# A change to a kernel

A Trainium2 kernel in Tile for eight cores. Each change is traced through the code before it is run; then its result is given, and at the end why.

## The inputs

From the reference program:

~~~python
D_MODEL = 1024
BATCH = 1
SEQ = 1024
DEPTH = 1
MIX_WIDTH = D_MODEL
POOL_WIDTH = MIX_WIDTH // 2
POOL_WINDOWS = (2, 4, 8, 16)
N_POOL_GROUPS = len(POOL_WINDOWS)
POOL_GROUP_DIM = POOL_WIDTH // N_POOL_GROUPS
ATTN_WIDTH = MIX_WIDTH - POOL_WIDTH
HEAD_DIM = 64
N_Q_HEADS = ATTN_WIDTH // HEAD_DIM
N_KV_HEADS = 2
GQA_GROUP = N_Q_HEADS // N_KV_HEADS
WINDOW = 128
BLOCK = 128
N_BUCKETS = 32
MAX_EXACT = N_BUCKETS // 2
MAX_DISTANCE = 128
IN_WIDTH = POOL_WIDTH + N_Q_HEADS * HEAD_DIM + 2 * N_KV_HEADS * HEAD_DIM
D_FF = -(-(8 * D_MODEL) // (3 * 256)) * 256
EPS = 1e-6
NEG_INF = -1e30
kernel_name = "hybrid_pool_swa_sink_t5bias_block"
_drawn_inputs = setup_float32
def setup_float32(seed: int = 0) -> dict:
    key = jax.random.key(0)
    ks = jax.random.split(key, 16)
    f32 = jnp.float32
    def w(k, shape, fan_in):
        return jax.random.normal(k, shape, f32) * (fan_in ** -0.5)
    def gain(k, shape):
        return 1.0 + 0.05 * jax.random.normal(k, shape, f32)
    return {
        "x": jax.random.normal(ks[0], (BATCH, SEQ, D_MODEL), f32),
        "g_pre_mix": gain(ks[1], (DEPTH, D_MODEL)),
        "w_in": w(ks[2], (DEPTH, D_MODEL, IN_WIDTH), D_MODEL),
        "w_pool": w(ks[3], (DEPTH, N_POOL_GROUPS, POOL_GROUP_DIM, POOL_GROUP_DIM), POOL_GROUP_DIM),
        "pool_scale": 1.0 + 0.1 * jax.random.normal(ks[4], (DEPTH, POOL_WIDTH), f32),
        "rel_bias": 0.5 * jax.random.normal(ks[5], (N_BUCKETS, N_Q_HEADS), f32),
        "sinks": 0.5 * jax.random.normal(ks[6], (DEPTH, N_Q_HEADS), f32),
        "w_out": w(ks[7], (DEPTH, MIX_WIDTH, D_MODEL), MIX_WIDTH),
        "g_post_mix": gain(ks[8], (DEPTH, D_MODEL)),
        "g_pre_ffn": gain(ks[9], (DEPTH, D_MODEL)),
        "w_gate": w(ks[10], (DEPTH, D_MODEL, D_FF), D_MODEL),
        "w_up": w(ks[11], (DEPTH, D_MODEL, D_FF), D_MODEL),
        "w_down": w(ks[12], (DEPTH, D_FF, D_MODEL), D_FF),
        "g_post_ffn": gain(ks[13], (DEPTH, D_MODEL)),
    }
def setup_float32(seed=0):
    import zlib
    import numpy as np
    out = dict(_drawn_inputs(seed))
    spreads = {}
    factors = {'sinks': 8.0}
    for name, (base, spread) in spreads.items():
        noise = np.random.default_rng([zlib.crc32(name.encode()), seed]).standard_normal(out[name].shape)
        drawn = base * np.exp(spread * noise) if base else spread * noise
        out[name] = __import__('jax').numpy.asarray(drawn.astype(out[name].dtype))
    for name, factor in factors.items():
        out[name] = (out[name] * factor).astype(out[name].dtype)
    return out
def setup_inputs():
    return {k: jnp.asarray(v).astype(jnp.bfloat16) for k, v in setup_float32(0).items()}
~~~

## The kernel

This version passes the check below.

~~~python
import math
import ml_dtypes
import numpy as np
import concourse.bass as bass
import concourse.tile as tile
from concourse import mybir
from concourse.libnrt import (
    PhysicalAddress,
    get_dma_mask_from_physical,
    logical_to_physical_core_id,
)
BF = mybir.dt.bfloat16
F32 = mybir.dt.float32
ALU = mybir.AluOpType
ACTF = mybir.ActivationFunctionType
ET = mybir.EngineType
NEG = -1e30
EPS = 1e-6
NF = 11
def input_shard_spec():
    return {
        "w_gate": (None, None, "hbm"),
        "w_up": (None, None, "hbm"),
        "w_down": (None, None, "hbm"),
    }
def _bucket_onehot():
    onehot = np.zeros((32, 128), np.float32)
    for n in range(128):
        if n < 16:
            b = n
        else:
            b = min(16 + int(math.log(n / 16.0) / math.log(8.0) * 16.0), 31)
        onehot[b, 127 - n] = 1.0
    return onehot.astype(ml_dtypes.bfloat16)
def _core_table():
    p = np.arange(128)[:, None]
    n = np.arange(128)[None, :]
    t = np.full((8, 128, 2, 128), 0.0, np.float32)
    t[:, :, 0, :] = np.where(n > 127 - p, 0.0, NEG)
    t[:, :, 1, :] = np.where(n <= 127 - p, 0.0, NEG)
    t[0, :, 0, :] = NEG
    return t.astype(ml_dtypes.bfloat16)
def _band_tables():
    cur = np.zeros((8, 128, 4, 128), np.float32)
    prev = np.zeros((8, 32, 4, 128), np.float32)
    n = np.arange(128)
    for r in range(8):
        for s in range(4):
            w = (2, 4, 8, 16)[s]
            cnt = np.minimum(n + 1, w) if r == 0 else np.full(128, w)
            lag = n[None, :] - n[:, None]
            cur[r, :, s, :] = ((lag >= 0) & (lag < w)) / cnt[None, :] - (lag == 0)
            if r:
                prev[r, :, s, :] = ((lag[96:] + 128) < w) / cnt[None, :]
    return cur.astype(ml_dtypes.bfloat16), prev.astype(ml_dtypes.bfloat16)
def kernel(tc, ins, outs):
    nc = tc.nc
    out = outs[0]
    c_onehot = nc.inline_tensor(_bucket_onehot(), name="c_onehot")
    c_core = nc.inline_tensor(_core_table(), name="c_core")
    cur, prev = _band_tables()
    c_band = nc.inline_tensor(cur, name="c_band")
    c_bandp = nc.inline_tensor(prev, name="c_bandp")
    c_id = nc.inline_tensor(
        np.stack([np.eye(128), np.eye(128)[::-1]], 1).astype(ml_dtypes.bfloat16),
        name="c_id",
    )
    d_rb = nc.dram_tensor("d_rb", [256, 8], BF)
    with (
        tc.sbuf_pool(name="sb", bufs=1) as sb,
        tc.sbuf_pool(name="wk", bufs=2) as wk,
        tc.psum_pool(name="pp", bufs=8) as pp,
        tc.manual_schedule(),
    ):
        _kernel(tc, nc, ins, out, sb, wk, pp, c_onehot, c_core, c_band, c_bandp, c_id, d_rb)
def _send(tc, cc, plan, sem, acquire=None, senders=lambda r: range(8) if r == 0 else ()):
    for arm in tc.SwitchCoreId([ET.Pool], n=512):
        rank = arm.logical % 8
        base = arm.logical - rank
        for tgt, o, i in plan(rank):
            phys = logical_to_physical_core_id(base + tgt, arm.node_id_4)
            pa = PhysicalAddress.from_phys(phys)
            mask = get_dma_mask_from_physical(arm.pa.phys, phys)
            cc.remote_dma(o, i, remote_sem=sem, pid=pa.pnc, routing_id=pa.rid,
                          dma_engine_mask=mask)
        if acquire is not None:
            total = 0
            for r in senders(rank):
                ps = logical_to_physical_core_id(base + r, arm.node_id_4)
                total += bin(get_dma_mask_from_physical(ps, arm.pa.phys)).count("1")
            if total:
                cc.wait_inc(sem, total, acquire=[acquire])
def _kernel(tc, nc, ins, out, sb, wk, pp, c_onehot, c_core, c_band, c_bandp, c_id, d_rb):
    x2d = ins["x"][0]
    win = ins["w_in"][0].rearrange("(c p) n -> p c n", p=128)
    def bank(nm):
        return pp.tile([128, 512], F32, name=nm, tag="ps")
    def after(ins_, on):
        tc.add_manual_dep(
            ins_.ins, on.ins.name,
            mybir.DependencyInfo(mybir.DependencyClass.Sync, mybir.DependencyReason.DATA),
            reason="paced load")
    h2T = sb.tile([128, 2, 8, 128], BF, name="h2T")
    x2o = sb.tile([128, 2, 512], BF, name="x2o")
    rxa = sb.tile([128, 2, NF, 128], BF, name="rxa")
    rxk = sb.tile([128, 3, 128], BF, name="rxk")
    rxu = sb.tile([128, 512], BF, name="rxu")
    rxs = sb.tile([128, 2, 1], F32, name="rxs")
    gat = sb.tile([128, 2, 4, 1024], BF, name="gat")
    ids = sb.tile([128, 2, 128], BF, name="ids")
    xt = sb.tile([128, 1024], BF, name="xt")
    wkv = sb.tile([128, 8, 256], BF, name="wkv")
    wq = sb.tile([128, 8, 512], BF, name="wq")
    wu = sb.tile([128, 8, 512], BF, name="wu")
    wout = sb.tile([128, 8, 1024], BF, name="wout")
    relb = sb.tile([32, 8], BF, name="relb")
    oneh = sb.tile([32, 128], BF, name="oneh")
    gr = sb.tile([8, 128], BF, name="gr")
    gr2 = sb.tile([12, 128], BF, name="gr2")
    snk = sb.tile([128, 8], BF, name="snk")
    cm = sb.tile([128, 2, 128], BF, name="cm")
    wpl = sb.tile([128, 4, 128], BF, name="wpl")
    gpm = sb.tile([128, 1024], BF, name="gpm")
    gpf = sb.tile([128, 512], BF, name="gpf")
    wg = sb.tile([128, 8, 1408], BF, name="wg")
    wup = sb.tile([128, 8, 1408], BF, name="wup")
    wdn = sb.tile([128, 2 * NF, 512], BF, name="wdn")
    wgv = ins["w_gate"][0].rearrange("(c p) n -> p c n", p=128)
    wuv = ins["w_up"][0].rearrange("(c p) n -> p c n", p=128)
    nc.scalar.dma_start(out=wpl[:], in_=ins["w_pool"][0].rearrange("g c d -> c g d"))
    nc.scalar.dma_start(out=relb[:], in_=ins["rel_bias"][:, :])
    nc.scalar.dma_start(out=oneh[:], in_=c_onehot[:])
    nc.scalar.dma_start(out=ids[:], in_=c_id[:])
    nc.scalar.dma_start(out=gr2[0:8, :], in_=ins["g_pre_ffn"][0].rearrange("(c p) -> c p", p=128))
    nc.scalar.dma_start(out=gr2[8:12, :], in_=ins["pool_scale"][0].rearrange("(c p) -> c p", p=128))
    s_pid = nc.sync.partition_id()
    s_tp = s_pid % 2
    row0 = nc.sync.snap(s_pid * 128)
    nc.sync.dma_start(out=xt[:], in_=x2d[bass.ds(row0, 128), :])
    nc.sync.dma_start(out=wkv[:], in_=win[:, :, 1024:1280])
    t_pid = nc.tensor.partition_id()
    t_tp = t_pid % 2
    aoff = [nc.tensor.snap(t_tp * (NF * 128)), nc.tensor.snap(t_tp * (-NF * 128) + NF * 128)]
    nc.gpsimd.dma_start(out=gr[:], in_=ins["g_pre_mix"][0].rearrange("(c p) -> c p", p=128))
    p_pid = nc.gpsimd.partition_id()
    nc.gpsimd.dma_start(out=snk[:], in_=ins["sinks"][:, :].to_broadcast([128, 8]))
    nc.gpsimd.dma_start(
        out=cm[:], in_=c_core[bass.ds(p_pid, 1)].rearrange("o p s n -> (o p) s n"))
    bandc = sb.tile([128, 4, 128], BF, name="bandc")
    bandp = sb.tile([128, 4, 128], BF, name="bandp")
    nc.gpsimd.dma_start(out=bandc[:], in_=c_band[bass.ds(p_pid, 1)].rearrange("o p s n -> (o p) s n"))
    nc.gpsimd.dma_start(
        out=bandp[96:128, :, :], in_=c_bandp[bass.ds(p_pid, 1)].rearrange("o p s n -> (o p) s n"))
    mhalf = sb.tile([128, 1], F32, name="mhalf")
    nc.vector.memset(mhalf[:], -0.5)
    ident, anti = ids[:, 0, :], ids[:, 1, :]
    warm = sb.tile([128, 1], F32, name="warm")
    nc.scalar.activation(warm[:], mhalf[:], ACTF.Exp)
    rps = bank("rps")
    wz = sb.tile([128, 512], BF, name="wz")
    nc.vector.memset(wz[:], 0.0)
    def warm_pe(n):
        wps = bank("wps")
        for _ in range(n):
            nc.tensor.matmul(wps[:], lhsT=wz[:, 0:128], rhs=wz[:], start=True, stop=True)
    warm_pe(3)
    nc.tensor.matmul(rps[:, 0:8], lhsT=oneh[:], rhs=relb[:], start=True, stop=True)
    rb = sb.tile([128, 8], BF, name="rb")
    nc.vector.tensor_copy(rb[:], rps[:, 0:8])
    last = []
    circ = sb.tile([128, 128, 8], BF, name="circ")
    bias1 = sb.tile([128, 8, 2, 128], BF, name="bias1")
    def load(o, i):
        d = nc.sync.dma_start(out=o, in_=i)
        if len(last) >= 3:
            after(d, last[-3])
        last.append(d)
        return d
    for j in range(2):
        nc.sync.dma_start(out=d_rb[128 * j:128 * j + 128, :], in_=rb[:])
    load(wq[:, :, 0:256], win[:, :, 512:768])
    nc.sync.dma_start(out=circ[:], in_=bass.AP(d_rb[:].tensor, 0, [[8, 128], [1, 1024]]))
    load(wu[:, 0:4, 0:256], win[:, 0:4, 0:256])
    wo = ins["w_out"][0]
    def loads1(dep):
        after(load(wu[:, 4:8, 0:256], win[:, 4:8, 0:256]), dep)
        load(wu[:, :, 256:512], win[:, :, 256:512])
        load(wq[:, :, 256:512], win[:, :, 768:1024])
        wo_load(2)
    def wo_load(j):
        return load(wout[:, 2 * j:2 * j + 2, :], wo[256 * j:256 * j + 256, :].rearrange("(c p) n -> p c n", p=128))
    def loads1b(dep):
        after(wo_load(0), dep)
        wo_load(1)
        wo_load(3)
        loads2()
    def loads2():
        load(gpm[:], ins["g_post_mix"][:, :].to_broadcast([128, 1024]))
        ffn_cols = [(a, a + 256 if a < 1280 else 1408) for a in range(0, 1408, 256)]
        ffn_pieces = []
        for a, b in ffn_cols:
            ffn_pieces += [(wg[:, :, a:b], wgv[:, :, a:b]), (wup[:, :, a:b], wuv[:, :, a:b])]
        for p in ffn_pieces:
            load(*p)
        for half in range(2):
            for a in range(0, NF, 4):
                b = min(a + 4, NF)
                r = (s_tp * 1408 if half == 0 else s_tp * -1408 + 1408) + a * 128
                load(wdn[:, half * NF + a:half * NF + b, :],
                     ins["w_down"][0][bass.ds(r, (b - a) * 128), :].rearrange("(c p) n -> p c n", p=128))
        load(gpf[:], ins["g_post_ffn"][:, bass.ds(s_tp * 512, 512)].to_broadcast([128, 512]))
    gkf = sb.tile([128, 20], F32, name="gkf")
    nsnk = sb.tile([128, 8], F32, name="nsnk")
    def rstd_of(early, late, nm):
        e = wk.tile([128, 1], F32, name=f"e_{nm}", tag="e_rstd", bufs=4)
        r = wk.tile([128, 1], F32, name=f"r_{nm}", tag="r_rstd", bufs=4)
        nc.gpsimd.tensor_scalar_add(e[:], early, EPS)
        nc.gpsimd.tensor_tensor(e[:], late, e[:], ALU.add)
        nc.gpsimd.tensor_tensor(r[:], e[:], mhalf[:], ALU.pow)
        return r
    def sumsq(ap, n, nm, eng="act"):
        junk = wk.tile([128, n], BF, name=f"j_{nm}", tag=f"junk_{eng}{n}")
        ms = wk.tile([128, 1], F32, name=f"ms_{nm}", tag="ms", bufs=8)
        if eng == "act":
            nc.scalar.activation(junk[:], ap, ACTF.Square, scale=1.0 / 32.0, accum_out=ms[:])
        else:
            nc.vector.scalar_tensor_tensor(junk[:], ap, 1.0 / 1024.0, ap, ALU.mult, ALU.mult,
                                           accum_out=ms[:])
        return ms
    def xsq():
        return [sumsq(xt[:, 0:512], 512, "xa"), sumsq(xt[:, 512:1024], 512, "xb", "dve")]
    def mkdiag(r, nm):
        diag = wk.tile([128, 128], BF, name=f"dg_{nm}", tag="diag")
        nc.vector.tensor_scalar_mul(diag[:], ident, r[:])
        return diag
    TPB = ((0, 1), (2, 3, 7), (4, 5, 6))
    def tp_pe(src, diag, nm):
        res = [bank(f"tp_{nm}{i}") for i in range(3)]
        for b, cs in enumerate(TPB):
            for j, c in enumerate(cs):
                nc.tensor.matmul(res[b][:, j * 128:(j + 1) * 128],
                                 lhsT=src[:, c * 128:(c + 1) * 128], rhs=diag[:],
                                 start=True, stop=True)
        return res
    def tp_ev(res, gsel, dst):
        for b in (0, 2):
            lo, n = TPB[b][0], len(TPB[b])
            nc.vector.tensor_tensor(
                dst[:, lo:lo + n, :], res[b][:, 0:n * 128].rearrange("p (c n) -> p c n", c=n),
                gkf[:, 8 * gsel + lo:8 * gsel + lo + n].unsqueeze(2).to_broadcast([128, n, 128]), ALU.mult)
        for j, c in enumerate(TPB[1]):
            nc.scalar.activation(dst[:, c, :], res[1][:, j * 128:(j + 1) * 128],
                                 ACTF.Copy, scale=gkf[:, 8 * gsel + c:8 * gsel + c + 1])
    hT = sb.tile([128, 8, 128], BF, name="hT")
    kvo = sb.tile([128, 3, 128], BF, name="kvo")
    qT = sb.tile([128, 4, 128], BF, name="qT")
    uN = sb.tile([128, 512], BF, name="uN")
    mixT = sb.tile([128, 8, 128], BF, name="mixT")
    def proj_q(v):
        qps = bank(f"qps{v}")
        for j in range(2):
            c = 2 * v + j
            for k in range(8):
                nc.tensor.matmul(qps[:, j * 128:(j + 1) * 128],
                                 lhsT=wq[:, k, c * 128:(c + 1) * 128],
                                 rhs=hT[:, k, :], start=(k == 0), stop=(k == 7))
        nc.scalar.activation(qT[:, 2 * v:2 * v + 2, :],
                             qps[:, 0:256].rearrange("p (a n) -> p a n", a=2), ACTF.Copy, scale=0.125)
    def proj_kv():
        kps, vps = bank("kps"), bank("vps")
        for k in range(8):
            nc.tensor.matmul(kps[:, 0:128], lhsT=wkv[:, k, 0:128], rhs=hT[:, k, :],
                             start=(k == 0), stop=(k == 7))
        for k in range(8):
            nc.tensor.matmul(vps[:, 0:128], lhsT=hT[:, k, :], rhs=wkv[:, k, 128:256],
                             start=(k == 0), stop=(k == 7))
        nc.scalar.copy(kvo[:, 0, :], kps[:, 0:128])
        nc.scalar.copy(kvo[64:128, 1, :], kps[0:64, 0:128])
        e = nc.scalar.copy(kvo[0:64, 1, :], kps[64:128, 0:128])
        nc.vector.tensor_copy(kvo[:, 2, :], vps[:, 0:128])
        _send(tc, cc, lambda r: [((r + 1) % 8, rxk[:], kvo[:])], cc.sems[8])
        return e
    def halo_wait(sem, dst):
        _send(tc, cc, lambda r: [], sem, acquire=dst, senders=lambda r: ((r - 1) % 8,))
    def proj_u(ups, j):
        for k in range(8):
            nc.tensor.matmul(ups[:, j * 256:(j + 1) * 256], lhsT=hT[:, k, :],
                             rhs=wu[:, k, j * 256:(j + 1) * 256], start=(k == 0), stop=(k == 7))
    def u_ev(ups, eng):
        e = eng(uN[:], ups[:])
        _send(tc, cc, lambda r: [((r + 1) % 8, rxu[96:128, :], uN[96:128, :])], cc.sems[12])
        return e
    def band_mm():
        bp = bank("bp")
        for s in range(4):
            nc.tensor.matmul(bp[:, s * 128:(s + 1) * 128], lhsT=rxu[96:128, s * 128:(s + 1) * 128],
                             rhs=bandp[96:128, s, :], start=True, stop=False)
            nc.tensor.matmul(bp[:, s * 128:(s + 1) * 128], lhsT=uN[:, s * 128:(s + 1) * 128],
                             rhs=bandc[:, s, :], start=False, stop=True)
        dT = wk.tile([128, 4, 128], BF, name="dT", tag="dT")
        nc.vector.tensor_copy(dT[:], bp[:].rearrange("p (s n) -> p s n", s=4))
        return dT
    def sc_args(i):
        kv, par = i // 2, i % 2
        return kv, par, slice(par * 64, (par + 1) * 64), kv ^ par
    def scores_own(i):
        kv, par, ps, ab = sc_args(i)
        res = bank(f"sps{i}")
        h0 = 4 * kv + par
        nc.tensor.matmul(res[:].rearrange("p (a n) -> p a n", a=2), lhsT=anti,
                         rhs=bias1[:, h0:h0 + 3:2, :, :].rearrange("p a k n -> p a (k n)"),
                         start=True, stop=False)
        for hp in range(2):
            nc.tensor.matmul(res[:, hp * 256 + 128:(hp + 1) * 256], lhsT=qT[ps, 2 * kv + hp, :],
                             rhs=kvo[ps, ab, :], start=False, stop=False)
        return res
    def scores_halo(i, res):
        kv, par, ps, ab = sc_args(i)
        for hp in range(2):
            nc.tensor.matmul(res[:, hp * 256:hp * 256 + 128], lhsT=qT[ps, 2 * kv + hp, :],
                             rhs=rxk[ps, ab, :], start=False, stop=(hp == 1))
    nsv = nsnk[:].rearrange("p (v h a) -> p v a h", h=2, a=2)
    class SM:
        pass
    def sm_new():
        o = SM()
        o.P = sb.tile([128, 8, 256], BF, name="P")
        o.m = sb.tile([128, 4, 2], F32, name="m")
        o.nm = sb.tile([128, 4, 2], F32, name="nm")
        o.es = sb.tile([128, 4, 2], F32, name="es")
        o.rs = sb.tile([128, 4, 2], F32, name="rs")
        o.PT = sb.tile([128, 4, 2, 2, 128], BF, name="PT")
        o.S = [None] * 4
        return o
    def sm_max(o, i):
        sl = o.S[i][:].rearrange("p (a n) -> p a n", a=2)
        sk = nsv[:, i // 2, i % 2, :]
        nc.vector.reduce_max(o.m[:, i, :], sl, axis=mybir.AxisListType.X)
        nc.vector.scalar_tensor_tensor(o.nm[:, i, :], o.m[:, i, :], -1.0, sk, ALU.mult, ALU.min)
        nc.gpsimd.tensor_sub(o.es[:, i, :], o.nm[:, i, :], sk)
    def sm_exp(o, i):
        for hp in range(2):
            nc.scalar.activation(o.P[:, 2 * i + hp, :], o.S[i][:, hp * 256:(hp + 1) * 256],
                                 ACTF.Exp, bias=o.nm[:, i, hp:hp + 1],
                                 accum_out=o.rs[:, i, hp:hp + 1])
        if i % 2:
            nc.scalar.activation(o.es[:, i - 1:i + 1, :], o.es[:, i - 1:i + 1, :], ACTF.Exp)
    def sm_fin(o, kv):
        rs = o.rs[:, 2 * kv:2 * kv + 2, :]
        nc.vector.tensor_add(rs, rs, o.es[:, 2 * kv:2 * kv + 2, :])
        nc.vector.reciprocal(rs, rs)
    def attn_pt(o, i, eng):
        pt = pp.tile([128, 2, 2, 128], BF, name=f"ptp{i}", tag="ps")
        for hp in range(2):
            for kb in range(2):
                nc.tensor.transpose(pt[:, kb, hp, :], o.P[:, 2 * i + hp, kb * 128:(kb + 1) * 128], ident)
        eng(o.PT[:, i], pt[:])
    mixN = sb.tile([128, 4, 2, 64], BF, name="mixN")
    def attn_pv(o, kv):
        po = pp.tile([128, 2, 2, 64], F32, name=f"po{kv}", tag="ps")
        for par in range(2):
            for hp in range(2):
                for kb in range(2):
                    nc.tensor.matmul(po[:, hp, par, :], lhsT=o.PT[:, 2 * kv + par, kb, hp, :],
                                     rhs=(rxk, kvo)[kb][:, 2, kv * 64:(kv + 1) * 64],
                                     start=(kb == 0), stop=(kb == 1))
        nc.vector.tensor_tensor(
            mixN[:, 2 * kv:2 * kv + 2, :, :], po[:],
            o.rs[:, 2 * kv:2 * kv + 2, :].rearrange("p a h -> p h a").unsqueeze(3).to_broadcast([128, 2, 2, 64]),
            ALU.mult)
    def mix_tp(kv, eng):
        tp = pp.tile([128, 2, 128], BF, name=f"mt{kv}", tag="ps")
        for c in range(2):
            nc.tensor.transpose(tp[:, c, :], mixN[:, 2 * kv + c, :, :].rearrange("p a n -> p (a n)"), ident)
        eng(mixT[:, 4 + 2 * kv:6 + 2 * kv, :], tp[:])
    def pool_mm(dT):
        mp = bank("mp")
        for s in range(4):
            nc.tensor.matmul(mp[:, s * 128:(s + 1) * 128], lhsT=wpl[:, s, :], rhs=dT[:, s, :],
                             start=True, stop=True)
        nc.vector.tensor_tensor(
            mixT[:, 0:4, :], mp[:].rearrange("p (s n) -> p s n", s=4),
            gkf[:, 16:20].unsqueeze(2).to_broadcast([128, 4, 128]), ALU.mult)
    mss = sb.tile([128, 2, 1], F32, name="mss")
    x2b = sb.tile([128, 1024], BF, name="x2b")
    aT = sb.tile([128, 2 * NF * 128], BF, name="aT")
    outb = sb.tile([128, 2, 512], BF, name="outb")
    def at_of(p):
        return aT[:, p * NF * 128:(p + 1) * NF * 128].rearrange("p (j n) -> p j n", n=128)
    def outproj(mx, ks):
        for hf in range(2):
            for k in ks:
                nc.tensor.matmul(mx[hf][:], lhsT=mixT[:, k, :], rhs=wout[:, k, hf * 512:(hf + 1) * 512],
                                 start=(k == 4), stop=(k == 7))
    def mid(mx):
        hs = [slice(0, 512), slice(512, 1024)]
        fg = sb.tile([128, 1024], F32, name="fg_m")
        ma = sumsq(mx[0][:], 512, "m0")
        mb = sumsq(mx[1][:], 512, "m1")
        nc.vector.tensor_tensor(fg[:, hs[0]], mx[0][:], gpm[:, hs[0]], ALU.mult)
        r = rstd_of(ma[:], mb[:], "m")
        nc.vector.tensor_tensor(fg[:, hs[1]], mx[1][:], gpm[:, hs[1]], ALU.mult)
        t = sb.tile([128, 512], BF, name="t_m")
        nc.scalar.activation(t[:], fg[:, hs[1]], ACTF.Copy, scale=r[:])
        nc.vector.scalar_tensor_tensor(x2b[:, hs[0]], fg[:, hs[0]], r[:], xt[:, hs[0]], ALU.mult, ALU.add)
        nc.vector.tensor_tensor(x2b[:, hs[1]], t[:], xt[:, hs[1]], ALU.add)
        ya = sumsq(x2b[:, hs[0]], 512, "y0")
        yb = sumsq(x2b[:, hs[1]], 512, "y1", "dve")
        return mkdiag(rstd_of(ya[:], yb[:], "y"), "y")
    def mid_tp(dg):
        tp_ev(tp_pe(x2b, dg, "y"), 1, h2T[:, 0, :, :])
        _send(tc, cc, lambda r: [(r ^ 1, h2T[:, 1, :, :], h2T[:, 0, :, :])], cc.sems[0])
        _send(tc, cc, lambda r: [(t, x2o[:, r % 2, :], x2b[:, (t % 2) * 512:(t % 2) * 512 + 512])
                                 for t in (r ^ 1, r)], cc.sems[1],
              acquire=x2o[:], senders=lambda r: (r, r ^ 1))
        cc.wait_inc(cc.sems[0], 16, acquire=[h2T[:, 1, :, :]])
    def ffn_up(b, lo, hi):
        for f0 in range(lo, hi, 2):
            nf = min(2, NF - f0)
            ps = pp.tile([128, 2, 2, 128], F32, name=f"gu{b}{f0}", tag="ps")
            for gu, w in ((0, wg), (1, wup)):
                for j in range(nf):
                    for k in range(8):
                        nc.tensor.matmul(ps[:, gu, j, :],
                                         lhsT=w[:, k, (f0 + j) * 128:(f0 + j + 1) * 128],
                                         rhs=h2T[:, b, k, :], start=(k == 0), stop=(k == 7))
            sg = wk.tile([128, 2, 128], F32, name=f"sg{b}{f0}", tag="sg", bufs=3)
            nc.scalar.activation(sg[:, 0:nf, :], ps[:, 0, 0:nf, :], ACTF.Silu)
            nc.vector.tensor_tensor(at_of(b)[:, f0:f0 + nf, :], sg[:, 0:nf, :], ps[:, 1, 0:nf, :], ALU.mult)
    def ffn_ship(p, lo, hi):
        sem = cc.sems[2 + 2 * p + (lo > 0)]
        _send(tc, cc, lambda r: [(r ^ 1, rxa[:, (r % 2) ^ p, lo:hi, :], at_of(p)[:, lo:hi, :])], sem)
        cc.wait_inc(sem, 16, acquire=[rxa[:, :, lo:hi, :]])
    def ffn_down(b, fp, lo, hi):
        own = aT[:, bass.ds(aoff[b], NF * 128)]
        for j in range(lo, hi):
            src = own[:, j * 128:(j + 1) * 128] if j < NF else rxa[:, b, j - NF, :]
            nc.tensor.matmul(fp[:], lhsT=src, rhs=wdn[:, j, :],
                             start=(j == 0), stop=(j == 2 * NF - 1))
    outv = out[0].rearrange("(s b p) d -> p b s d", b=2, p=128)
    def fin_a(b, fp):
        junk = wk.tile([128, 512], BF, name=f"j_o{b}", tag="junk_act512")
        nc.scalar.activation(junk[:], fp[:], ACTF.Square, scale=1.0 / 32.0, accum_out=mss[:, b, :])
        _send(tc, cc, lambda r: [(r ^ 1, rxs[:, b, :], mss[:, b, :])], cc.sems[6 + b])
        cc.wait_inc(cc.sems[6 + b], 16, acquire=[rxs[:, b, :]])
        fg = wk.tile([128, 512], F32, name=f"fg_o{b}", tag="fg_o")
        nc.vector.tensor_tensor(fg[:], fp[:], gpf[:], ALU.mult)
        return fg
    def fin_b(b, fg, pieces):
        r = rstd_of(mss[:, b, :], rxs[:, b, :], f"o{b}")
        n = 512 // pieces
        for i in range(pieces):
            s = slice(i * n, (i + 1) * n)
            nc.vector.scalar_tensor_tensor(outb[:, b, s], fg[:, s], r[:], x2o[:, b, s],
                                           ALU.mult, ALU.add)
            def plan(rk):
                sp, tp = rk // 2, rk % 2
                return [(0, gat[:, b, sp, tp * 512 + i * n:tp * 512 + (i + 1) * n], outb[:, b, s])]
            gv = gat[:, b, :, :].rearrange("p s (t i n) -> p s t i n", t=2, i=pieces)[:, :, :, i, :]
            ov = outv[:, b].rearrange("p s (t i n) -> p s t i n", t=2, i=pieces)[:, :, :, i, :]
            _send(tc, cc, plan, cc.sems[(9 if b == 0 else 10) + i], acquire=gv)
            with tc.If(s_pid == 0):
                if pieces == 1:
                    nc.sync.dma_start(out=outv[:, b], in_=gat[:, b, :, :])
                else:
                    for t in range(2):
                        nc.sync.dma_start(out=ov[:, :, t, :], in_=gv[:, :, t, :])
    V, A = nc.vector.tensor_copy, nc.scalar.copy
    q1 = xsq()
    r1 = rstd_of(q1[1][:], q1[0][:], "x1")
    with tc.collective(
        replica_groups=[list(range(8))],
        shared_outs=[rxk[:], rxu[96:128, :], h2T[:, 1, :, :], x2o[:], rxa[:], rxs[:], gat[:]],
        sems=13,
    ) as cc:
        warm_pe(6)
        gps = bank("gps")
        nc.tensor.matmul(gps[:, 0:8], lhsT=gr[:], rhs=ident[0:8, 0:8], start=True, stop=True)
        d1 = mkdiag(r1, "x1")
        nc.vector.tensor_copy(gkf[:, 0:8], gps[:, 0:8])
        t1 = tp_pe(xt, d1, "x1")
        tp_ev(t1, 0, hT)
        warm_pe(2)
        nc.vector.tensor_scalar_mul(nsnk[:], snk[:], -1.0)
        sm = sm_new()
        def bias_mask(v, kb, eng):
            eng.tensor_tensor(
                bias1[:, 4 * v:4 * v + 4, kb, :], circ[:, :, 4 * v:4 * v + 4].rearrange("p n h -> p h n"),
                cm[:, kb, :].unsqueeze(1).to_broadcast([128, 4, 128]), ALU.add)
        loads1(proj_kv())
        gps2 = bank("gps2")
        nc.tensor.matmul(gps2[:, 0:12], lhsT=gr2[:], rhs=ident[0:12, 0:12], start=True, stop=True)
        nc.vector.tensor_copy(gkf[:, 8:20], gps2[:, 0:12])
        proj_q(0)
        bias_mask(0, 0, nc.vector)
        bias_mask(0, 1, nc.vector)
        bias_mask(1, 1, nc.gpsimd)
        bias_mask(1, 0, nc.vector)
        halo_wait(cc.sems[8], rxk[:])
        ups = bank("ups")
        warm_pe(4)
        for i in range(2):
            sm.S[i] = scores_own(i)
            scores_halo(i, sm.S[i])
        for i in range(2):
            sm_max(sm, i)
            sm_exp(sm, i)
        proj_u(ups, 0)
        warm_pe(1)
        proj_u(ups, 1)
        e = u_ev(ups, V)
        loads1b(e)
        halo_wait(cc.sems[12], rxu[96:128, :])
        attn_pt(sm, 0, V)
        proj_q(1)
        attn_pt(sm, 1, V)
        for i in range(2, 4):
            sm.S[i] = scores_own(i)
            scores_halo(i, sm.S[i])
        sm_fin(sm, 0)
        for i in range(2, 4):
            sm_max(sm, i)
            sm_exp(sm, i)
        attn_pv(sm, 0)
        dT = band_mm()
        mix_tp(0, V)
        warm_pe(2)
        pool_mm(dT)
        mx = [bank(f"mx{i}") for i in range(2)]
        outproj(mx, (4, 5))
        attn_pt(sm, 2, A)
        attn_pt(sm, 3, V)
        nc.scalar.activation(warm[:], mhalf[:], ACTF.Silu)
        sm_fin(sm, 1)
        attn_pv(sm, 1)
        outproj(mx, (0, 1))
        mix_tp(1, V)
        outproj(mx, (2, 3))
        outproj(mx, (6, 7))
        warm_pe(20)
        dg = mid(mx)
        mid_tp(dg)
        ffn_up(0, 0, 6)
        ffn_ship(0, 0, 6)
        ffn_up(0, 6, NF)
        ffn_ship(0, 6, NF)
        ffn_up(1, 0, 6)
        ffn_ship(1, 0, 6)
        ffn_up(1, 6, NF)
        ffn_ship(1, 6, NF)
        fp0 = bank("fp0")
        ffn_down(0, fp0, 0, 22)
        fp1 = bank("fp1")
        ffn_down(1, fp1, 0, 3)
        fg0 = fin_a(0, fp0)
        fin_b(0, fg0, 1)
        ffn_down(1, fp1, 3, 22)
        fg1 = fin_a(1, fp1)
        fin_b(1, fg1, 2)
~~~

## The check

Each version is built for the chip and then run in the instruction-level simulator with its race detector on. The run must end, and the outputs must be finite and agree with the reference within bounds. A version can fail by a data race, a semaphore race, a deadlock, NaN or inf, wrong values, a read of memory that it has not written, or a refusal by the build. The simulator fills memory that was never written with NaN and refuses most reads of bytes that still belong to an earlier tile. Tile gives a tile its slot at its first write; tiles of one tag take their slots in the order in which the code first writes them, while other ready work may be reordered; a deadlock over slots is found when the kernel is built.

## Change 1, to the kernel above

~~~diff
--- before.py
+++ after.py
@@ -384,7 +384,6 @@
     mss = sb.tile([128, 2, 1], F32, name="mss")
     x2b = sb.tile([128, 1024], BF, name="x2b")
     aT = sb.tile([128, 2 * NF * 128], BF, name="aT")
-    outb = sb.tile([128, 2, 512], BF, name="outb")
     def at_of(p):
         return aT[:, p * NF * 128:(p + 1) * NF * 128].rearrange("p (j n) -> p j n", n=128)
     def outproj(mx, ks):
@@ -451,11 +450,11 @@
         n = 512 // pieces
         for i in range(pieces):
             s = slice(i * n, (i + 1) * n)
-            nc.vector.scalar_tensor_tensor(outb[:, b, s], fg[:, s], r[:], x2o[:, b, s],
+            nc.vector.scalar_tensor_tensor(gat[:, b, 0, s], fg[:, s], r[:], x2o[:, b, s],
                                            ALU.mult, ALU.add)
             def plan(rk):
                 sp, tp = rk // 2, rk % 2
-                return [(0, gat[:, b, sp, tp * 512 + i * n:tp * 512 + (i + 1) * n], outb[:, b, s])]
+                return [(0, gat[:, b, sp, tp * 512 + i * n:tp * 512 + (i + 1) * n], gat[:, b, 0, s])] if rk else []
             gv = gat[:, b, :, :].rearrange("p s (t i n) -> p s t i n", t=2, i=pieces)[:, :, :, i, :]
             ov = outv[:, b].rearrange("p s (t i n) -> p s t i n", t=2, i=pieces)[:, :, :, i, :]
             _send(tc, cc, plan, cc.sems[(9 if b == 0 else 10) + i], acquire=gv)
@@ -537,7 +536,7 @@
         mix_tp(1, V)
         outproj(mx, (2, 3))
         outproj(mx, (6, 7))
-        warm_pe(20)
+        warm_pe(17)
         dg = mid(mx)
         mid_tp(dg)
         ffn_up(0, 0, 6)
~~~

### Trace

1. The diff, in order.
 - Hunk 1 drops `outb`, [128, 2, 512] BF, which is 2048 bytes per partition in pool `sb`.
 - Hunk 2 sends the `scalar_tensor_tensor` result to `gat[:, b, 0, s]`. It makes that slice the source of the remote DMA and appends `if rk else []` to `plan`. It touches `gat` and semaphores 9, 10 and 11.
 - Hunk 3 changes `warm_pe(20)` to `warm_pe(17)`, in one bank of tag `ps`.

2. Names and legality. Is `outb` read anywhere else? Its uses were the VectorE output and the source in `plan`, and both are replaced. `gat` is [128, 2, 4, 1024] BF, so with b and 0 fixed, `s` selects 512 elements at b=0, or 256 at b=1. That matches `fg[:, s]` and `x2o[:, b, s]`. Output and inputs are in SBUF at partition 0, and bf16 addresses are even. Space shrinks.

3. Do local writes collide with incoming ones? All remote writes target core 0.
 - Rank 0 writes its own `gat[:, b, 0, i*n:(i+1)*n]`.
 - Rank 1 (sp=0, tp=1) lands at columns 512+i*n of row 0.
 - Rank 2 (sp=1, tp=0) lands at row 1, columns from 0.
 - Rank 7 (sp=3, tp=1) lands at row 3, columns from 512.
 No sender other than rank 0 owns row 0, columns 0 to 511, so core 0's VectorE write is disjoint from every arrival. On cores 1 to 7, `gat` receives nothing remotely, and the staging slice is their own.

4. Is the staging slice overwritten while its send reads it? At b=0, i=0 it is `gat[:, 0, 0, 0:512]`. At b=1 the pieces are `gat[:, 1, 0, 0:256]` and `[256:512]`. Each slice is written once, so reuse closes by index.

5. Rank 0's data. With rk=0, sp=tp=0, the old destination was `gat[:, b, 0, i*n:(i+1)*n]`, precisely where VectorE now writes. The empty plan therefore leaves no value missing, and the later output DMA reads finished bytes through the local dependency on `gat`.

6. Does the wait count follow the shorter plan? The call is `_send(tc, cc, plan, cc.sems[(9 if b == 0 else 10) + i], acquire=gv)`. It passes no `senders`, so the default `senders=lambda r: range(8) if r == 0 else ()` applies. On core 0 the loop runs r=0,1,...,7 and adds `bin(get_dma_mask_from_physical(ps, arm.pa.phys)).count("1")` each time, r=0 included. It does not consult `plan`.

7. Size of the r=0 term. Could a core's mask to itself be empty? The `x2o` exchange sends for `t in (r ^ 1, r)` and waits with `senders=lambda r: (r, r ^ 1)`, so a self send is made and its mask bits are counted there. The former final gather likewise sent rank 0 to itself and counted r=0. A self transfer carries data and must use at least one DMA engine, so the term is positive. The pair waits of 16, as in `cc.wait_inc(cc.sems[0], 16, ...)`, suggest 16 bits per route. On that figure the target is 8*16=128.

8. Increments at b=0, i=0 on `cc.sems[9]`:
 - rank 0: plan empty, no `remote_dma`, 0;
 - rank 1: 16, total 16;
 - rank 4: total 64;
 - rank 7: total 112.
 Core 0 waits for 128 and reaches 112. No other statement uses index 9: `6 + b` gives 6 and 7, kv uses 8, `rxu` uses 12, and FFN uses 2 to 5. A local VectorE write does not raise this remote semaphore. If the self mask had another width m>0, the shortage would be m.

9. The other gathers. At b=1, i=0 uses semaphore 10 and i=1 uses 11, each with the same missing rank 0 contribution. Cores 1 to 7 have `senders` equal to `()`, so total is 0 and they emit no wait. Only core 0 is held, and its output DMA at `tc.If(s_pid == 0)` reads `gv`, which is acquired by the unmet wait.

10. `warm_pe(17)`: each matmul writes `wps` from `wz` with `start=True, stop=True`. Nothing reads the bank, so three fewer of them alter neither value nor slot order. The Trainium skill's tensor page ties PE activity to clock rate only.

11. Weighing. The buffer aliasing is disjoint and correct in value. The count is not: the plan drops rank 0 while the default sender list still includes it. This is certain on every schedule and is met first at the b=0 gather. Whether the builder objects to a local write into a shared output is not shown by these lines. The forecast is a hang on core 0 at `cc.sems[9]`.

Verdict before the run: it deadlocks (chance of passing: 3 in 100).

### Result

The version deadlocked.

~~~text
concourse.bass_interp.DeadlockException: Deadlock detected!
 Core 0 deadlocked waiting for Sem110 (collective_9_88), sem=80 is_ge 96 in instruction I-32463
 Core 0 deadlocked waiting for Sem97 (barrier_Pool_Activation_PE_DVE_SP_release), sem=0 is_ge 1 in instruction I-21267
~~~

## Trying a fix

Step 6 found it: the default `senders` counts r=0 although `plan` sends nothing there. Core 0's Sem110 (collective_9_88) stands at 80 of 96, so the missing term is 16; step 8's 112 and 128 were too large. Semaphores 10 and 11 share the slip and this call.

~~~diff
--- before.py
+++ after.py
@@ -458,5 +458,6 @@
             gv = gat[:, b, :, :].rearrange("p s (t i n) -> p s t i n", t=2, i=pieces)[:, :, :, i, :]
             ov = outv[:, b].rearrange("p s (t i n) -> p s t i n", t=2, i=pieces)[:, :, :, i, :]
-            _send(tc, cc, plan, cc.sems[(9 if b == 0 else 10) + i], acquire=gv)
+            _send(tc, cc, plan, cc.sems[(9 if b == 0 else 10) + i], acquire=gv,
+                  senders=lambda r: range(1, 8) if r == 0 else ())
             with tc.If(s_pid == 0):
                 if pieces == 1:
~~~

Core 0 now announces ranks 1 to 7 only, 80 on semaphore 9, and semaphores 10 and 11 lose the same term; space is unchanged. The new risk is order: the count no longer covers rank 0's own slice, so the output DMA must still wait for VectorE's write to `gat` although `gv` is acquired over it in between. Tile's dependency tracking should keep that edge, but the printed lines do not prove it. Chance of passing: 77 in 100.

The patched version passed the check.

The pass confirms that the seven sending ranks satisfy the new count, and the race detector reports nothing between rank 0's own slice and the output DMA, the order that the forecast left open; the patched version was not run on a chip. The patch cures the fault: it corrects the announced total and adds no order. Nothing of the change is given up, and the one call covers all three gathers. `warm_pe(17)` was not tested alone.

## Why change 1 failed

The rule that decides the case is how the tools treat an announced count: the total must not exceed what the senders deliver, and by default `cc.wait_inc` holds no engine, so what stalls is a later access to the acquired `gv`. In the kernel before the change, rank 0's send to itself supplied its share.

A chip run would likely be harmed too: the Trainium skill's page on hangs lists an unsatisfiable semaphore wait as a cause.

The trace in hindsight. The trace's forecast of a hang on core 0 was right. Step 6 decided it, with step 8's entry for rank 0: the total ignores `plan`, and rank 0 sends nothing.

Step 7 is false in "the target is 8*16=128": the target was 96. The 16 in `cc.wait_inc(cc.sems[0], 16, ...)` belongs to the pair route, and the message gives the same width for the self route; the trace stretched it by guess to all routes.

Step 8 is false in "total 112" and "waits for 128 and reaches 112": the semaphore stood at 80 against 96. Its "rank 4: total 64" rests on the same guess. The shortage for the self send, 16, is right.

The patched version settles the doubt in step 11 about a local write into a shared output: the build accepts it.

To carry over. When a change drops a sender from a remote transfer plan, check that the receiver's announced total drops the same sender, since here `plan` and `senders` are separate arguments. Take the mask widths per route and do not assume one width for all.
